# A change to a kernel

A Trainium2 kernel in Tile. Each change is traced through the code before it is run; then its result is given, and at the end why.

## The inputs

From the reference program:

~~~python
D_MODEL = 1024
BATCH = 1
SEQ = 128
DEPTH = 2
DEC_BATCH = 1
DEC_SEQ = 512
PAST_LEN = 128
GRID_W = 64
POOL_WINDOWS = (2, 4, 8, 16)
POOL_GROUPS = 4
POOL_CH = D_MODEL // 16
POOL_WIDTH = POOL_GROUPS * POOL_CH
FNET_HEADS = 4
FNET_CH = D_MODEL // 16
FNET_WIDTH = FNET_HEADS * FNET_CH
ATTN_HEADS = 4
QK_DIM = D_MODEL // 16
V_DIM = 2 * QK_DIM
Q_WIDTH = ATTN_HEADS * 2 * QK_DIM
ATTN_WIDTH = ATTN_HEADS * V_DIM
IN_WIDTH = POOL_WIDTH + FNET_WIDTH + 2 * Q_WIDTH + ATTN_WIDTH
MIX_WIDTH = POOL_WIDTH + FNET_WIDTH + ATTN_WIDTH
IN_SPLITS = (POOL_WIDTH, POOL_WIDTH + FNET_WIDTH, POOL_WIDTH + FNET_WIDTH + Q_WIDTH, POOL_WIDTH + FNET_WIDTH + 2 * Q_WIDTH)
D_FF = 2816
N_MOD = 9
ROPE_BASE = 10000.0
ROPE_AXIS_DIM = QK_DIM // 2
Q_BLOCK = 128
ATTN_SCALE = QK_DIM ** -0.5
EPS = 1e-6
kernel_name = 'hybrid_pool_fourier_diffattn_prefix_step'
_drawn_inputs = setup_inputs
def setup_inputs(seed: int = 0) -> dict:
    key = jax.random.key(seed)
    ks = jax.random.split(key, 25)
    def nrm(i, shape, s):
        return jax.random.normal(ks[i], shape, jnp.float32) * s
    return {
        'x_prompt': nrm(0, (BATCH, SEQ, D_MODEL), 1.0),
        'x_sample': nrm(1, (DEC_BATCH, DEC_SEQ, D_MODEL), 1.0),
        'cache_k': nrm(2, (DEC_BATCH, DEPTH, PAST_LEN, ATTN_HEADS, 2 * QK_DIM), 1.0),
        'cache_v': nrm(3, (DEC_BATCH, DEPTH, PAST_LEN, ATTN_HEADS, V_DIM), 1.0),
        'c': nrm(4, (DEC_BATCH, D_MODEL), 1.0),
        'c_ctx': nrm(5, (D_MODEL,), 1.0),
        'norm_g': 1.0 + nrm(6, (DEPTH, 3, D_MODEL), 0.1),
        'ada_w': nrm(7, (DEPTH, D_MODEL, N_MOD * D_MODEL), 0.5 * D_MODEL ** -0.5),
        'ada_b': nrm(8, (DEPTH, N_MOD * D_MODEL), 0.02),
        'ffn1_wi': nrm(9, (DEPTH, D_MODEL, 2 * D_FF), D_MODEL ** -0.5),
        'ffn1_wo': nrm(10, (DEPTH, D_FF, D_MODEL), D_FF ** -0.5),
        'ffn2_wi': nrm(11, (DEPTH, D_MODEL, 2 * D_FF), D_MODEL ** -0.5),
        'ffn2_wo': nrm(12, (DEPTH, D_FF, D_MODEL), D_FF ** -0.5),
        'w_in': nrm(13, (DEPTH, D_MODEL, IN_WIDTH), D_MODEL ** -0.5),
        'w_out': nrm(14, (DEPTH, MIX_WIDTH, D_MODEL), MIX_WIDTH ** -0.5),
        'q_norm_g': 1.0 + nrm(15, (DEPTH, QK_DIM), 0.1),
        'k_norm_g': 1.0 + nrm(16, (DEPTH, QK_DIM), 0.1),
        'lam_q1': nrm(17, (DEPTH, QK_DIM), 0.1),
        'lam_k1': nrm(18, (DEPTH, QK_DIM), 0.1),
        'lam_q2': nrm(19, (DEPTH, QK_DIM), 0.1),
        'lam_k2': nrm(20, (DEPTH, QK_DIM), 0.1),
        'attn_out_g': 1.0 + nrm(21, (DEPTH, V_DIM), 0.1),
        'pool_w': nrm(22, (DEPTH, POOL_GROUPS, POOL_CH, POOL_CH), POOL_CH ** -0.5),
        'pool_scale': 1.0 + nrm(23, (DEPTH, POOL_WIDTH), 0.1),
        'fnet_w': nrm(24, (DEPTH, FNET_HEADS, FNET_CH, FNET_CH), FNET_CH ** -0.5),
    }
def setup_inputs(seed=0):
    import zlib
    import numpy as np
    out = dict(_drawn_inputs(seed))
    spreads = {}
    factors = {'q_norm_g': 5.733,
     'lam_q1': 8.0,
     'lam_k1': 7.757,
     'lam_q2': 2.868,
     'lam_k2': 8.0,
     'attn_out_g': 2.683,
     'pool_scale': 2.994}
    for name, (base, spread) in spreads.items():
        noise = np.random.default_rng([zlib.crc32(name.encode()), seed]).standard_normal(out[name].shape)
        drawn = base * np.exp(spread * noise) if base else spread * noise
        out[name] = jnp.asarray(drawn.astype(out[name].dtype))
    for name, factor in factors.items():
        out[name] = (out[name] * factor).astype(out[name].dtype)
    return out
~~~

## The kernel

This version passes the check below. Parts that the changes do not touch are left out, as marked.

~~~python
import math
from collections import deque
import numpy as np
import concourse.bass as bass
import concourse.tile as tile
from concourse import mybir
from concourse.masks import make_identity
F32 = mybir.dt.float32
F32R = mybir.dt.float32r
I32 = mybir.dt.int32
AF = mybir.ActivationFunctionType
ALU = mybir.AluOpType
AX = mybir.AxisListType
D = 1024
L = 2
# ... lines 16 to 19 left out
NFF = DFF // 128
KD = D // 128
EPS = 1e-6
FFG = (4, 2, 4, 4, 4, 4)
FIRST = 4
SLOT = 2048
NSLOT = 8
USE = {
    "S2": ("B11", "D", True), "A22": ("X4", "D", False), "S5": ("B22", "C", True),
    "A11": ("X3", "C", False), "S1": ("X1", "A", True), "S7": ("X7", "A", False),
# ... lines 30 to 41 stand in the diff
)
NORM_KS = ((), (), (), ((0, 1), ()), ((2, 3), ()), ((4, 5), ()), ((6, 7), ()), ((), (0, 1)))
class Geo:
    def __init__(self, m, chunk):
# ... lines 46 to 49 left out
MIX, FFN = Geo(256, 128), Geo(320, 80)
CH = (slice(0, 64), slice(64, 128))
# ... lines 52 to 56 left out
    def __init__(self, key, units, src, prep=None, frees=(), n=512, early=False):
        self.key, self.units, self.src, self.prep, self.frees, self.n = key, units, src, prep, frees, n
        self.early, self.at = early, None
class Kernel:
    def __init__(self, tc, A):
        self.tc, self.nc, self.A = tc, tc.nc, A
    def slot(self, shape, dtype, name):
        i = self.freeslots.popleft()
        t = self.pool.tile(shape, dtype, name=name, tag=f"s{i}")
        return i, t
    def unslot(self, i):
        self.freeslots.append(i)
# ... lines 69 to 71 left out
    def psum(self, name="ps"):
        return self.pp.tile([128, 2, 512], F32, name=name, tag="ps")
    def part(self, ps, g):
        n = self.geo.n[g]
        return ps[:, 0, 512 - n :] if g == 0 else ps[:, 1, :n]
    def ffn_convs(self, f, u0):
        nc = self.nc
        out = []
        def conv(name, j, units, src, prep=None, frees=()):
# ... lines 81 to 90 left out
        for j in first:
            a = ab(j)[0]
            eng = nc.gpsimd if ("S5", j) in ON_POOL[f != (0, 0)] else nc.vector
# ... lines 94 to 97 left out
        def s6(r, eng=nc.vector):
            into(q(r[1], 0), q(r[1], 0), q(r[0], 0), ALU.subtract, eng)
        def s7(r, eng=nc.vector):
# ... lines 101 to 114 left out
        j0, ud = 0, u0 + 2 * NFF
        for name, j in ((name, j) for j in first for name in ("S1", "S7", "S6")):
            a, b = ab(j)
            if name == "S1":
                eng = nc.gpsimd if ("S1", j) in ON_POOL[f != (0, 0)] else nc.vector
# ... lines 120 to 124 left out
        for gi, gn in enumerate(FFG):
# ... lines 126 to 155 left out
        self.raws, self.rawfree, self.rawon = {}, deque(range(3)), set(range(3))
        self.ready, self.wready = {}, deque()
        self.open, self.wslots, self.now = None, 0, 0
    def w_dma(self):
        while self.loads and self.rawfree and self.loads[0] not in self.raws:
            u, i = self.loads.popleft(), self.rawfree.popleft()
            if i < 5:
                tag = f"raw{i}" if i < 3 else f"ada{4 - i}"
                raw = self.rawp.tile([128, 1024], F32, name="raw", tag=tag, bufs=1)[:]
            else:
                raw = self.scraw[:, i - 5, :]
            self.nc.sync.dma_start(
                out=raw, in_=self.A["w"][u * 131072 : u * 131072 + 131072].rearrange("(p n) -> p n", p=128)
            )
            self.raws[u] = (i, raw, self.now)
    def w_split(self, force=False):
# ... lines 172 to 185 left out
        if any(u not in self.raws for u in c.units):
# ... lines 187 to 210 left out
        src = c.src([self.raws[u][1] for u in c.units])
        nc.scalar.activation(hi, src, AF.Copy)
        nc.gpsimd.tensor_tensor(lo, src, hi.bitcast(F32), op=ALU.subtract)
# ... lines 214 to 222 left out
        if self.convs and self.convs[0].early and not self.hold:
            if all(u in self.raws and self.raws[u][2] + 2 <= self.now for u in self.convs[0].units):
                self.w_prep(self.convs[0])
        return True
    def w_prep(self, c):
        if c.prep:
            c.prep([self.raws[u][1] for u in c.units])
            c.prep, c.at = None, self.now
    def prep(self, key):
        c = next((c for c in self.convs if c.key == key), None)
        if c and all(u in self.raws for u in c.units):
# ... lines 234 to 244 stand in the diff
                assert not self.raw_busy(i)
                self.rawon.add(i)
                self.rawfree.append(i)
    def less_raws(self, ids):
        for i in ids:
            self.rawon.discard(i)
            if i in self.rawfree:
                self.rawfree.remove(i)
    def raw_busy(self, i):
        return any(r[0] == i for r in self.raws.values())
    def pump(self, cap=None, n=99):
        old = self.wcap
        self.wcap = old if cap is None else cap
        while n and self.w_split():
            n -= 1
        self.wcap = old
# ... lines 261 to 264 left out
    def w_done(self, rec):
        rec[2] += 1
        if rec[3] and rec[2] == rec[1]:
            self.wslots -= 1
            self.unslot(rec[0])
    def w_free(self, it):
        self.w_done(it[0])
    def block(self, key):
        while key not in self.ready:
            assert self.w_split(True), (key, self.convs[0].key)
# ... lines 275 to 347 stand in the diff
        elif s in (2, 8):
# ... lines 349 to 407 stand in the diff
    def mm3(self, out, w, x, start, stop):
        mm = self.nc.tensor.matmul
        mm(out, w[0], x[0], start=start, stop=False)
# ... lines 411 to 418 left out
        for _ in range(3):
# ... lines 420 to 428 left out
        for _ in range(3):
# ... lines 430 to 433 left out
    def split_store(self, hi, lo, src, scale=None):
        nc = self.nc
        if scale is None:
            nc.scalar.activation(hi, src, AF.Copy)
            nc.vector.tensor_tensor(lo, src, hi.bitcast(F32), op=ALU.subtract)
        else:
            nc.scalar.activation(hi, src, AF.Identity, scale=scale)
            nc.vector.scalar_tensor_tensor(
                out=lo, in0=src, scalar=scale, in1=hi.bitcast(F32), op0=ALU.mult, op1=ALU.subtract
            )
    def ntile(self, name, n):
# ... lines 445 to 451 stand in the diff
            self.acc_live += 1
            self.acc[g] = self.ntile("acc", self.geo.n[g])
            nc.scalar.activation(self.acc[g], xd, AF.Square)
# ... lines 455 to 461 stand in the diff
        m = self.geo.chunk
        n = self.geo.n[g] // m
        ps = self.psum("ss")
        for c in range(n):
            nc.tensor.matmul(
                ps[:m, 0, c : c + 1], self.acc[g][:, c * m : c * m + m], self.ones, start=True, stop=True,
            )
        v, y, a = (self.sp.tile([128, 4], F32, name=nm, tag=nm)[:m, :n] for nm in ("nv", "ny", "na"))
        nc.vector.tensor_scalar(
            out=v, in0=ps[:m, 0, :n], scalar1=1.0 / D, scalar2=EPS, op0=ALU.mult, op1=ALU.add
        )
        self.rsqrt(v, y, a)
        self.rtok[g] = y
        self.acc_live -= 1
# ... lines 476 to 478 left out
        ps = self.psum("bc")
# ... lines 480 to 490 left out
        for c0, c1, cond in pieces or self.geo.pieces[g]:
# ... lines 492 to 499 left out
        for c0, c1, cond in pieces or self.geo.pieces[g]:
# ... lines 501 to 511 left out
        for c0, c1, cond in pieces:
# ... lines 513 to 529 left out
            t = self.pool.tile([128, 3, 1280], F32, name="hf", tag="big16")
# ... lines 531 to 534 left out
                self.pool.tile([128, 1280], F32, name="hf", tag=f"big{i}2")[:] for i in range(2)
            ]
    def hf_ks(self, l, s, g, ks):
        for k in ks:
            t = self.hf[g][k // 4][:, k % 4 * 320 : k % 4 * 320 + 320]
            self.norm_scaled(l, s, g, k, t)
            self.norm_shift(l, s, g, k, t, t)
# ... lines 542 to 546 left out
    def x_lo(self, name, src):
        hi, lo = self.X[name]
        self.nc.vector.tensor_tensor(lo, src, hi.bitcast(F32), op=ALU.subtract)
    def hf_second(self, l, s, step):
        nc = self.nc
        if step == 0:
            self.norm_ss(1)
        elif step == 1:
            self.norm_bc(1)
            self.hf, self.X = [None, None], {}
            self.hf_tile(1)
            self.xop("B11", "H2")
            self.xop("X4", "H3")
        elif step == 2:
            self.hf_ks(l, s, 1, (0, 1))
        elif step == 3:
            self.hf_ks(l, s, 1, (2, 3))
            self.x_hi("B11", self.hf[1][0])
        elif step == 4:
            self.hf_ks(l, s, 1, (4, 5))
            self.x_lo("B11", self.hf[1][0])
        elif step == 5:
            self.hf_ks(l, s, 1, (6, 7))
    def proj(self, ps, wt, g):
        w = wt[:].rearrange("p two (k m) -> p two k m", k=KD)
        c = slice(*self.geo.half[g])
        self.now += 2
        for k in range(KD):
            self.mm3(
                self.part(ps, g), (w[:, 0, k, :], w[:, 1, k, :]), (self.hk(0, k)[:, c], self.hk(1, k)[:, c]),
                k == 0, k == KD - 1,
            )
    def cut(self, pair):
# ... lines 580 to 588 stand in the diff
                in1=self.x[:, d, c0:c1], op0=ALU.mult, op1=ALU.add,
            )
    def down_evac(self, l, s, d, g, ps, nxt):
        o, e = self.geo.half[g]
        self.x_add(l, s, d, ps, self.geo.pieces[g], o)
        if nxt is None:
            self.nc.sync.dma_start(out=self.A["yt"][d * 128 : (d + 1) * 128, o:e], in_=self.x[:, d, o:e])
        elif self.geo is MIX or g:
            self.sq_acc(g, d)
# ... lines 598 to 604 left out
    def down(self, l, s, pieces, nxt, get, free, ahead, rest=None):
        n = len(pieces)
        self.geo = MIX if nxt is not None and nxt[1] == 1 else FFN
        if self.geo is FFN:
            self.wcap = 8
        for g in (1, 0):
            pss = {}
            for d, ks in self.late(n, ahead) if g else [(d, range(n)) for d in range(KD)]:
                self.now += 1
                w = get(d)
                if d not in pss:
                    pss[d] = self.psum()
                ps = pss[d]
                for k in ks:
                    self.mm3(self.part(ps, g), w(k), pieces[k](g), k == 0, k == n - 1)
# ... lines 620 to 633 stand in the diff
                    self.pump(n=2)
                if g == 0:
                    if nxt is not None and nxt[1] == 1:
                        if d == 1:
                            self.ada_second(False)
# ... lines 639 to 645 stand in the diff
                            self.new_h()
                            self.norm_ss(1)
                        elif d == 2:
                            self.norm_bc(1)
                        elif d > 2:
                            self.norm_ks(*nxt, 1, NORM_KS[d][0], 1)
                            self.norm_ks(*nxt, 1, NORM_KS[d][1], 0)
                    elif nxt is not None:
                        self.hf_second(*nxt, d)
                    if nxt is None or nxt[1] == 1 or d < 6:
                        self.pump()
    def down_part(self, l, s, pieces, get, free=None, ds=range(KD), ahead=0):
        n = len(pieces)
        pss = {}
        for d, ks in self.late(n, ahead) if ahead else [(d, range(n)) for d in ds]:
# ... lines 661 to 665 left out
            for g in (1, 0):
                for k in ks:
                    self.mm3(self.part(ps, g), w(k), pieces[k](g), k == 0, k == n - 1)
# ... lines 669 to 672 left out
            m = 512 - self.geo.n[0]
            flat = ps[:].rearrange("p a b -> p (a b)")[:, m : m + NT]
            self.x_add(l, s, d, flat, ((0, NLAT, 0), (NLAT, NT, 1)), 0)
# ... lines 676 to 686 stand in the diff
        x0, x1 = self.X[x]
        for i, (w, v) in enumerate(((w0, x0), (w1, x0), (w0, x1))):
            for k in range(4):
# ... lines 690 to 694 left out
    def ffn(self, l, s, gate, nxt):
        nc = self.nc
        f = (l, s // 2)
        self.geo = FFN
# ... lines 699 to 701 left out
        tt, add, sub, mul = nc.vector.tensor_tensor, ALU.add, ALU.subtract, ALU.mult
# ... lines 703 to 723 left out
        def banks(p, names):
            t = self.psum()
            for i, n in enumerate(names):
                p[n] = t[:, i, :320]
        def step(p, name, now=None, pump=99):
# ... lines 729 to 761 left out
        def first():
            self.hold = True
            ps = [new(0), new(1)] + [{"j": j, "neg": True, "early": True} for j in (2, 3)]
            for p, ab in zip(ps[2:], (("y", "t"), ("acc", "sq"))):
                p["a"], p["b"] = (self.nb[n][:, :NT] for n in ab)
            def st(name, j, now=None, pump=0):
                if name == "S2":
                    banks(ps[j], "DC")
                elif name in ("S1", "S6"):
                    banks(ps[j], "A" if name == "S1" else "E")
# ... lines 772 to 780 stand in the diff
                self.norm_ss(0)
            self.prep((f, "S5", 2))
            self.prep((f, "S5", 3))
            self.x_lo("X4", self.x4)
            self.pump(n=4)
            st("S2", 2)
            self.norm_bc(0)
            self.hf_tile(0)
            b2 = self.hf[0]
# ... lines 790 to 820 left out
            Q = self.pool.tile([128, 3, 1280], F32R, name="Q", tag="big16")
# ... lines 822 to 832 left out
            pairs = av(FFG[0])
# ... lines 834 to 861 left out
            self.pump()
            st("S7", 3)
            if l == s == 0:
                self.ada_tick()
            end()
            last("S6", 3)
            self.pump()
            end()
            self.hold = False
            self.pump()
            if self.ada_todo:
                self.less_raws((4, 5, 6))
                self.ada_stop = False
# ... lines 875 to 904 stand in the diff
            n = len(pieces)
            per = 4 // n
            def get(d):
                _, hi, lo = self.block((f, "D", (gi, d // per)))
                o = d % per * n * 128
                return lambda k: tuple(w[:, o + k * 128 : o + k * 128 + 128] for w in (hi, lo))
            def free(d):
                if d % per == per - 1:
                    self.block_free((f, "D", (gi, d // per)))
            if gi < len(FFG) - 1:
                self.down_part(l, gate, pieces, get, free, ahead=2 if n == 4 else 3)
            else:
                if s == 0:
# ... lines 918 to 925 stand in the diff
                for v in vslots:
                    self.unslot(v)
            j0 += gn
    def mix_consts(self, l):
        nc, A = self.nc, self.A
        t = self.pool.tile([128, 2048], F32, name="mixc", tag="sc")
# ... lines 932 to 950 left out
        ps = self.psum("cwps")
# ... lines 952 to 958 left out
    def pool_windows(self, pp, inv):
        nc = self.nc
        steps = []
        def add(out, a, b, op):
            steps.append(lambda: nc.gpsimd.tensor_tensor(out(), a(), b(), op=op))
        for i in range(2):
            p = pp[i]
            bufs = {}
            def buf(n, bufs=bufs):
                if n not in bufs:
                    bufs[n] = self.tp.tile([128, PADW], F32, name="win", tag="tb")
                return bufs[n]
            src = lambda i=i: pp[i]
            lo, hi = 0, PADW
            for n, (a, b) in enumerate(((1, 0), (1, 1), (2, 2), (4, 4))[: 2 + 2 * i]):
# ... lines 974 to 979 left out
                src = lambda n=n, buf=buf: buf(n % 2)
# ... lines 981 to 991 left out
    def qk_chain(self, ps, t, i, hp, out):
        nc = self.nc
        f3 = lambda ap: ap.rearrange("p (h d) -> p h d", d=64)
        src, o3 = f3(ps), f3(out)
        sq = self.ntile("sq", 256)
# ... lines 997 to 999 left out
            t2 = self.ntile("sq", 256)
# ... lines 1001 to 1012 left out
    def qk_scale(self, i, hp, ts, ahead=2):
# ... lines 1014 to 1026 left out
        def scale():
            for t in ts:
# ... lines 1029 to 1034 left out
                self.wait.append((self.tick + ahead, hp, t, u))
        self.defer.append((self.tick + 2, scale))
    def flush(self, ps, every=False):
# ... lines 1038 to 1042 left out
        while ready():
            todo = []
            while ready() and len(todo) < (1 if self.wait[0][1] else 2):
                todo.append(self.wait.popleft()[1:])
# ... lines 1047 to 1061 left out
        for c, dst, src in ops:
            nc.scalar.activation(dst[CH[c]], src, AF.Copy)
        for c, dst, src in ops:
# ... lines 1065 to 1101 left out
        ps = self.psum("qk")
# ... lines 1103 to 1106 left out
    def v_tile(self, w, t, hp):
        ps = self.psum("v")
        self.seg_tile(ps, w, t)
        self.flush(ps, t == 1)
        assert all(e[1:3] != (hp, t) for e in self.wait), (self.tick, hp, t, [e[:3] for e in self.wait])
# ... lines 1112 to 1114 left out
    def kqv_start(self, l, hp):
        nc, A = self.nc, self.A
# ... lines 1117 to 1157 left out
    def softmax(self, n, hp, t, h, ss, sums):
# ... lines 1159 to 1163 left out
        nb = self.sp.tile([128, 2], F32, name="nb", tag="nb")
# ... lines 1165 to 1193 left out
        ps = self.psum("to")
# ... lines 1195 to 1219 left out
        junk = self.ntile("t", 128)
# ... lines 1221 to 1230 left out
        on = self.ntile("y", 256)
        nc.gpsimd.tensor_tensor(f3(on), f3(self.oS), r.unsqueeze(2).to_broadcast([128, 2, 128]), op=ALU.mult)
        self.fin.append((n, hp, t, on))
    def out_T(self, ps):
        _, hp, t, on = self.fin.popleft()
# ... lines 1236 to 1246 left out
    def mixing(self, l, nxt):
        nc, A = self.nc, self.A
# ... lines 1249 to 1251 left out
        self.wait, self.defer, self.fin, self.outs, self.tick = deque(), deque(), deque(), deque(), 0
        self.kb = [self.pool.tile([128, 2 * NT], F32R, name="kb", tag=f"big{c}2") for c in range(2)]
        self.kx = [
            self.rawp.tile([128, 1024], F32R, name="kx", tag=f"ada{i}", bufs=1) for i in range(2)
# ... lines 1256 to 1258 left out
        self.wait.append((4, 0, -1, cks[0]))
# ... lines 1260 to 1298 left out
        self.wait.append((self.tick + 1, 1, -1, cks[1]))
# ... lines 1300 to 1319 left out
        st = {}
# ... lines 1321 to 1396 left out
        def y_unit(c):
# ... lines 1398 to 1411 left out
            slot, y = self.slot([128, SLOT], F32, "y")
# ... lines 1413 to 1435 left out
        def part(ds):
# ... lines 1437 to 1456 left out
        for n in range(len(steps) + 1):
            if n < len(steps):
                hp, t, h = steps[n]
                if h == 0:
                    state[hp, t] = self.sp.tile([128, 4], F32, name="sums", tag="sums")
                sums = state[hp, t][:, 2 * h : 2 * h + 2]
# ... lines 1463 to 1497 left out
        def get(d):
            while 8 * len(its) < 6 * d + 6:
                its.append(self.w_get())
# ... lines 1501 to 1504 left out
        def free(d):
            while 8 * len(done) + 8 <= 6 * d + 6:
                done.append(self.w_free(its[len(done)]))
        self.more_raws((3, 4, 5, 6))
# ... lines 1509 to 1527 stand in the diff
                t = cp.tile(shape, F32, name=f"{nm}{l}")
# ... lines 1529 to 1535 stand in the diff
        gao = cp.tile([128, L], F32, name="gao")
        self.gao = [gao[:, l : l + 1] for l in range(L)]
        nc.sync.dma_start(out=gao[:], in_=A["gao"])
        self.lam = self.pool.tile([128, L, 4, 64], F32, name="lam", tag="big06")
        nc.sync.dma_start(out=self.lam[:], in_=A["lam"].partition_broadcast(128))
        self.lsum = cp.tile([128, L, 2], F32, name="lsum")
        self.nlams = cp.tile([128, L], F32, name="nlam")
# ... lines 1543 to 1551 left out
    def lam_exp(self, l):
# ... lines 1553 to 1555 left out
        nc.vector.scalar_tensor_tensor(
            out=self.nlams[:, l : l + 1], in0=self.lsum[:, l, 1:2], scalar=-init, in1=self.lsum[:, l, 0:1],
            op0=ALU.add, op1=ALU.subtract,
        )
        nc.vector.tensor_scalar(
            out=self.gao[l], in0=self.gao[l], scalar1=1.0 - init, scalar2=None, op0=ALU.mult
        )
# ... lines 1563 to 1667 stand in the diff
        self.stream()
# ... lines 1669 to 1681 stand in the diff
            tc.tile_pool(name="rawp", bufs=1) as self.rawp,
            tc.tile_pool(name="tp", bufs=2) as self.tp,
            tc.tile_pool(name="sp", bufs=4) as self.sp,
            tc.tile_pool(name="pp", bufs=4, space=bass.MemoryType.PSUM) as self.pp,
            tc.manual_schedule(),
        ):
            self.nb = {n: self.cp.tile([128, 768], F32, name=n) for n in ("acc", "sq", "t", "y")}
            self.nturn = dict.fromkeys(self.nb, 1)
            self.consts()
            self.start()
            for l in range(L):
                self.ffn(l, 0, 2, (l, 1))
# ... lines 1694 to 1700 stand in the diff
    f = np.float32
    a = {k: np.asarray(v) for k, v in inp.items()}
# ... lines 1703 to 1712 stand in the diff
    m["gao"] = a["attn_out_g"].T
    m["lam"] = np.stack([a["lam_q1"], a["lam_k1"], a["lam_q2"], a["lam_k2"]], 1)
    m["ck"] = a["cache_k"][0].reshape(L, 128, 512)
    m["cv"] = a["cache_v"][0].reshape(L, 128, 512)
    def swap(g):
        return g.reshape(L, 2, 2, 16)[:, :, ::-1].reshape(L, 64)
# ... lines 1719 to 1729 left out
    parts = []
    for l in range(L):
        def ffn(wi, wo):
# ... lines 1733 to 1735 left out
            j0 = 0
# ... lines 1737 to 1765 left out
    row = np.repeat(np.arange(rows, dtype=f), 64)
# ... lines 1767 to 1794 left out
def kernel(**inputs):
# ... lines 1796 to 1799 left out
    A = {}
    for name, v in arrays.items():
        A[name] = nc.dram_tensor(f"in_{name}", v.shape, F32, kind="ExternalInput").ap()
    for name, shape in _OUTS.items():
        A[name] = nc.dram_tensor(f"out_{name}", shape, F32, kind="ExternalOutput").ap()
# ... lines 1805 to 1808 left out
    yt = got["out_yt"]
# ... lines 1810 to 1814 left out
~~~

## The check

Each version is built for the chip and then run in the instruction-level simulator with its race detector on. The run must end, and the outputs must be finite and agree with the reference within bounds. A version can fail by a data race, a semaphore race, a deadlock, NaN or inf, wrong values, a read of memory that it has not written, or a refusal by the build. The simulator fills memory that was never written with NaN and refuses most reads of bytes that still belong to an earlier tile. Tile gives a tile its slot at its first write; tiles of one tag take their slots in the order in which the code first writes them, while other ready work may be reordered; a deadlock over slots is found when the kernel is built. The race detector takes semaphore waits and drains, with what follows from them, as order. Queue order serves between TensorE's matmuls and transposes, except in the row-tile case below; on another engine it does not order a compute instruction's write after an earlier compute instruction's read, whatever the distance. It also counts as data races, when nothing orders them, two engines on one PSUM bank and 32-partition quadrant, reads included; two matmuls from different row tiles of one tiling mode into one bank and quadrant; and two Pool instructions in which different Q7 cores both read or both write the same 16 partitions, the cores being counted from each operand's start partition. A wait on an engine's compute instruction covers its earlier compute instructions. Most reads of SBUF or PSUM bytes last written under another tensor's name are refused, padding included.

## Change 1, to the kernel above

~~~diff
--- before.py
+++ after.py
@@ -30,12 +30,7 @@
     "S6": ("X6", "E", True),
 }
 PADW = 672
-PLAN = {
-    2: ("", "q", "v", "q", "", "q", "", "q"),
-    4: ("q", "vq", "q", "vq", "q", "vq", "q", "q"),
-    "mix": ("Q", "vQ", "Q", "vQ", "Q", "", "", ""),
-}
-MORE = ((1, 0), (5, 0), (5, 1))
+ADA_AT = (1, 5)
 ON_POOL = (
     (("S1", 0), ("S1", 1), "X7", "X6"),
     (("S1", 0), ("S1", 1), "X6", ("S5", 2), ("S5", 3)),
@@ -234,11 +229,10 @@
             self.w_prep(c)
     def more_raws(self, ids):
         if 4 in ids:
-            assert not self.ada_raw and self.ada_half is None
-            self.ada_lent = True
+            assert not self.ada_raw and not self.ada_two
             self.ada_free.clear()
         if 5 in ids:
-            self.sc = None
+            self.sc_lent = True
             self.scraw = self.pool.tile([128, 2, 1024], F32, name="scraw", tag="sc")
         for i in ids:
             if i not in self.rawon:
@@ -275,73 +269,56 @@
         return self.ready[key]
     def block_free(self, key):
         self.w_done(self.ready.pop(key)[0])
-    def ada_dma(self):
-        l, n = self.ada_todo.popleft()
-        tag = self.ada_free.popleft()
-        raw = (self.pool if tag == "big12" else self.rawp).tile([128, 1024], F32, name="ada", tag=tag, bufs=1)
-        self.nc.sync.dma_start(out=raw[:], in_=self.A["adat"][l, n])
-        self.ada_raw.append((l, n, raw[:], tag, self.now))
     def ada_load(self):
         while self.ada_todo and self.ada_free and not self.ada_stop:
-            self.ada_dma()
-    def ada_compute(self):
-        self.ada_rest()
-        l, n, w, tag, _ = self.ada_raw.popleft()
-        self.ada_dot(l, n, w, 0)
-        self.ada_half = (l, n, w, tag)
+            l, n = self.ada_todo.popleft()
+            buf = self.ada_free.popleft()
+            src = self.A["adat"][l, n : n + 2]
+            if buf == "sc":
+                t = self.pool.tile([128, 2, 1024], F32, name="ada", tag="sc")
+                self.nc.sync.dma_start(out=t[:], in_=src.rearrange("n p k -> p n k"))
+                w = [t[:, i, :] for i in range(2)]
+            else:
+                w = []
+                for i, (pool, tag) in enumerate(((self.rawp, "ada0"), (self.pool, "big12"))):
+                    t = pool.tile([128, 1024], F32, name="ada", tag=tag, bufs=1)
+                    self.nc.sync.dma_start(out=t[:], in_=src[i])
+                    w.append(t[:])
+            self.ada_raw.append((l, n, w, buf, self.now))
+    def ada_burst(self, pairs):
+        nc = self.nc
+        units = [w for _, _, ws in pairs for w in ws]
+        parts = 4 // len(units)
+        ps = self.psum("ada")
+        n = KD // parts
+        for i in range(n):
+            for q in range(4):
+                k = q % parts * n + i
+                nc.tensor.matmul(
+                    ps[32 * q : 32 * q + 32, 0, :128], self.scP[:, k, :],
+                    units[q // parts][:, k * 128 : k * 128 + 128], start=(i == 0), stop=(i == n - 1),
+                )
+        row = self.sp.tile([128, 128], F32, name="arow", tag="arow", bufs=1)
+        nc.scalar.copy(row[:], ps[:, 0, :128])
+        self.ada_half = ([(l, n) for l, n, _ in pairs], parts, ps, row)
     def ada_rest(self):
-        if self.ada_half is not None:
-            l, n, w, tag = self.ada_half
-            self.ada_dot(l, n, w, 1)
-            self.finish_mod(l, n)
-            self.ada_done(tag)
-            self.ada_half = None
-            self.ada_load()
-    def ada_done(self, tag):
-        if tag == "ada0" or self.ada_two:
-            self.ada_free.append(tag)
-    def ada_slow(self):
-        nc = self.nc
-        if self.ada_late is None:
-            if not self.ada_raw or self.ada_raw[0][4] + 2 > self.now:
-                return
-            l, n, w, tag, _ = self.ada_raw.popleft()
-            part = self.sp.tile([128, 2, 2], F32, name="apart", tag="apart", bufs=1)
-            todo = deque()
-            for j in range(2):
-                c = slice(512 * j, 512 * j + 512)
-                for cond, out in enumerate((self.nb["yt"[j]][:, :512], w[:, c])):
-                    todo.append((out, w[:, c], self.sc[:, cond, c], part[:, j, cond : cond + 1]))
-            self.ada_late = (l, n, tag, part, todo, deque())
-        l, n, tag, part, todo, sums = self.ada_late
-        if sums:
-            out, s = sums.popleft()
-            nc.scalar.activation(out, out, AF.Identity, accum_out=s)
-        if todo:
-            out, w, c, s = todo.popleft()
-            nc.gpsimd.tensor_tensor(out, w, c, op=ALU.mult)
-            sums.append((out, s))
-        elif not sums:
-            nc.vector.tensor_tensor(self.modraw[l][:, n, :], part[:, 0, :], part[:, 1, :], op=ALU.add)
-            self.finish_mod(l, n)
-            self.ada_done(tag)
-            self.ada_late = None
-    def ada_flush(self):
-        self.ada_rest()
-        while self.ada_late is not None:
-            self.ada_slow()
-    def ada_dot(self, l, n, w, cond):
-        junk = self.tp.tile([128, PADW], F32, name="junk", tag="tb").bitcast(mybir.dt.bfloat16)[:, :1024]
-        self.nc.vector.scalar_tensor_tensor(
-            out=junk, in0=w, scalar=1.0, in1=self.sc[:, cond, :],
-            op0=ALU.mult, op1=ALU.mult, accum_out=self.modraw[l][:, n, cond : cond + 1],
-        )
-    def finish_mod(self, l, n, m=1):
+        if self.ada_half is None:
+            return
+        nc = self.nc
+        pairs, parts, ps, row = self.ada_half
+        nc.tensor.transpose(ps[:, 1, :128], row[:], self.ident[:])
+        t = ps[:, 1, :128].rearrange("p (u s c) -> p u s c", s=parts, c=32)
+        for i, (l, n) in enumerate(pairs):
+            sl = slice(n, n + 2)
+            for j in range(parts):
+                b = self.modv[l][:, sl, :] if j else self.adab[l][:, sl].unsqueeze(2).to_broadcast([128, 2, 2])
+                nc.vector.tensor_tensor(self.modv[l][:, sl, :], t[:, 2 * i : 2 * i + 2, j, :2], b, op=ALU.add)
+            self.finish_mod(l, n, 2)
+        self.ada_half = None
+    def finish_mod(self, l, n, m):
         nc = self.nc
         sl, s = slice(n, n + m), n // 8
         out = self.modv[l][:, sl, :]
-        b = self.adab[l][:, sl].unsqueeze(2).to_broadcast([128, m, 2])
-        nc.vector.tensor_tensor(out, self.modraw[l][:, sl, :], b, op=ALU.add)
         if s % 3 == 1:
             g = self.ng[l][:, s // 3, n % 8 : n % 8 + m].unsqueeze(2).to_broadcast([128, m, 2])
             nc.vector.scalar_tensor_tensor(out=out, in0=out, scalar=1.0, in1=g, op0=ALU.add, op1=ALU.mult)
@@ -349,59 +326,32 @@
             nc.vector.tensor_scalar(out=out, in0=out, scalar1=0.5, scalar2=None, op0=ALU.mult)
         self.modset.update((l, i) for i in range(n, n + m))
     def ada_second(self, on):
+        if not on:
+            self.ada_rest()
+            while "two" in [r[3] for r in self.ada_raw]:
+                self.now += 4
+                self.ada_tick()
+                self.ada_rest()
+            if "two" in self.ada_free:
+                self.ada_free.remove("two")
         self.ada_two = on
-        tags = [t for *_, t, _ in self.ada_raw] + list(self.ada_free)
-        if on and "big12" not in tags:
-            self.ada_free.append("big12")
-        if not on:
-            while "big12" in [t for *_, t, _ in self.ada_raw]:
-                self.ada_compute()
-                self.ada_flush()
-            self.ada_flush()
-            if "big12" in self.ada_free:
-                self.ada_free.remove("big12")
-    def ada_tick(self, how="v"):
-        if not self.ada_todo and not self.ada_raw and self.ada_late is None and self.ada_half is None:
-            return
+    def ada_tick(self):
         self.ada_rest()
-        if self.sc is None:
-            if not self.raw_busy(5) and not self.raw_busy(6) and 5 not in self.rawon:
-                self.sc_in()
-            return
-        if self.ada_lent and 4 not in self.rawon and not self.raw_busy(4):
-            self.ada_lent = False
-            self.ada_free.append("ada0")
-        if self.sc_raw is not None:
-            if self.sc_raw + 3 > self.now:
-                return
-            self.nc.scalar.activation(self.sc[:], self.sc[:], AF.Silu)
-            self.sc_raw = None
-        if how == "Q":
-            if self.ada_late is not None:
-                self.ada_slow()
-        elif how == "q":
-            self.ada_slow()
-        elif self.ada_raw and (self.ada_raw[0][4] + 3 <= self.now or not self.ada_free):
-            self.ada_compute()
+        if self.sc_lent and not any(i in self.rawon or self.raw_busy(i) for i in (5, 6)):
+            self.sc_lent = False
+            self.ada_free.append("sc")
+        if self.ada_two and "two" not in self.ada_free and not any(r[3] == "two" for r in self.ada_raw):
+            if 4 not in self.rawon and not self.raw_busy(4):
+                self.ada_free.append("two")
+        pairs = []
+        while self.ada_raw and len(pairs) < 2 and self.ada_raw[0][4] + 4 <= self.now:
+            l, n, w, buf, _ = self.ada_raw.popleft()
+            pairs.append((l, n, w))
+            if buf == "sc" or self.ada_two:
+                self.ada_free.append(buf)
+        if pairs:
+            self.ada_burst(pairs)
         self.ada_load()
-    def sc_in(self):
-        self.sc = self.pool.tile([128, 2, 1024], F32, name="sc", tag="sc")
-        self.nc.sync.dma_start(out=self.sc[:], in_=self.A["cc"].partition_broadcast(128))
-        self.sc_raw = self.now
-    def first_sc(self):
-        nc = self.nc
-        row = self.rawp.tile([128, 1024], F32, name="ada", tag="ada0", bufs=1)[:2]
-        nc.sync.dma_start(out=row, in_=self.A["cc"])
-        nc.scalar.activation(row, row, AF.Silu)
-        self.sc = self.pool.tile([128, 2, 1024], F32, name="sc", tag="sc")
-        for cond in range(2):
-            ps = self.psum("sc")
-            for j in range(2):
-                nc.tensor.matmul(
-                    ps[:, j, :], self.ident[:2, cond : cond + 1].to_broadcast([2, 128]),
-                    row[:, j * 512 : j * 512 + 512], start=True, stop=True,
-                )
-            nc.scalar.copy(self.sc[:, cond, :].rearrange("p (j n) -> p j n", j=2), ps[:])
     def mod(self, l, s, d, cond):
         assert (l, 8 * s + d) in self.modset, (l, s, d)
         return self.modv[l][:, 8 * s + d, cond : cond + 1]
@@ -445,7 +395,7 @@
         self.nturn[name] ^= 1
         o = 384 * self.nturn[name]
         return self.nb[name][:, o : o + n]
-    def sq_acc(self, g, d):
+    def sq_acc(self, g, d, eng=None):
         nc = self.nc
         xd = self.x[:, d, slice(*self.geo.half[g])]
         if d == 0:
@@ -455,7 +405,7 @@
         else:
             sq = self.ntile("sq", self.geo.n[g])
             nc.scalar.activation(sq, xd, AF.Square)
-            eng = nc.vector if self.geo is FFN and g == 0 and d > 4 else nc.gpsimd
+            eng = eng or (nc.vector if self.geo is FFN and g == 0 and d > 4 else nc.gpsimd)
             eng.tensor_tensor(self.acc[g], sq, self.acc[g], op=ALU.add)
     def norm_ss(self, g):
         nc = self.nc
@@ -580,9 +530,9 @@
         return lambda g: tuple(t[:, slice(*self.geo.half[g])] for t in pair)
     def x_add(self, l, s, d, ps, pieces, o):
         while (l, 8 * s + d) not in self.modset:
-            self.now += 1
-            self.ada_flush()
+            self.now += 2
             self.ada_tick()
+            self.ada_rest()
         for c0, c1, cond in pieces:
             self.nc.vector.scalar_tensor_tensor(
                 out=self.x[:, d, c0:c1], in0=ps[:, c0 - o : c1 - o], scalar=self.mod(l, s, d, cond),
@@ -620,14 +570,13 @@
                 if ks[-1] != n - 1:
                     continue
                 if g == d == 0:
-                    self.ada_flush()
+                    self.ada_rest()
                 if g == 0:
                     free(d)
                 self.down_evac(l, s, d, g, self.part(ps, g), nxt)
                 self.ada_rest()
-                if g == 1 and self.geo is MIX:
-                    for how in PLAN["mix"][d]:
-                        self.ada_tick(how)
+                if g == 1 and self.geo is MIX and d in ADA_AT:
+                    self.ada_tick()
                 if rest is not None and g == 1 and d == 2:
                     rest()
                 if g == 1 and self.geo is FFN:
@@ -639,7 +588,7 @@
                             while self.ada_raw or self.ada_todo:
                                 self.now += 2
                                 self.ada_tick()
-                            self.ada_flush()
+                            self.ada_rest()
                             self.mix_consts(nxt[0])
                             self.kqv = []
                             self.cks = [self.kqv_start(nxt[0], hp) for hp in range(2)]
@@ -676,11 +625,8 @@
             self.ada_rest()
             if free:
                 self.pump()
-                plan = PLAN[n]
-                if (l, 8 * s + KD - 1) not in self.modset:
-                    plan = ["v"] * 8
-                for how in plan[d]:
-                    self.ada_tick(how)
+                if d in ADA_AT or (l, 8 * s + KD - 1) not in self.modset:
+                    self.ada_tick()
     def prod(self, key, x, out, start):
         mm = self.nc.tensor.matmul
         _, w0, w1 = self.block(key)
@@ -772,9 +718,12 @@
                 step(ps[j], name, now, pump)
             def last(name, j):
                 st(name, j, lambda: finish(ps[j], pairs[j]))
-            st("S2", 0)
+            for j in range(2):
+                st("S2", j)
+                if self.hooks:
+                    self.hooks.pop(0)()
+                    self.pump(n=2)
             b1 = self.hf[1]
-            st("S2", 1)
             tt(self.x4, b1[1], b1[0], op=sub)
             self.x_hi("X4", self.x4)
             if self.rtok[0] is None:
@@ -875,30 +824,26 @@
             return pairs
         j0 = 0
         for gi, gn in enumerate(FFG):
-            if gi == len(FFG) - 1:
-                self.ada_two = s == 0
             pairs = first() if gi == 0 else None
             for j in range(FIRST if gi == 0 else j0, j0 + gn):
                 p = new(j)
                 if s and j == NFF - 2:
                     self.ada_stop = True
-                banks(p, "DA")
-                banks(p, "CE")
+                banks(p, "DC")
+                banks(p, "AE")
                 step(p, "S2")
                 end(1)
                 step(p, "S5")
                 end()
                 step(p, "A22")
-                self.ada_tick("q")
-                if l == s == 0 and (gi, j - j0) in MORE:
-                    self.ada_tick()
+                self.ada_tick()
                 step(p, "A11")
                 step(p, "S1")
-                self.ada_tick()
+                if l == s == 0:
+                    self.ada_tick()
                 step(p, "S6")
                 if pairs is None:
                     pairs = av(gn)
-                self.ada_tick("q")
                 step(p, "S7", lambda: finish(p, pairs[j - j0]))
             end()
             pieces = [self.cut(p) for p in pairs]
@@ -918,8 +863,10 @@
                     self.less_raws((3,))
                 else:
                     self.ada_second(False)
-                    self.ada_flush()
-                    assert not self.ada_raw
+                    while self.ada_raw:
+                        self.now += 4
+                        self.ada_tick()
+                    self.ada_rest()
                     if nxt is not None:
                         self.more_raws((3, 4, 5, 6))
                 self.down(l, gate, pieces, nxt, get, free, 2)
@@ -1509,19 +1456,21 @@
         self.down(l, 5, pieces, nxt, get, free, 0, rest)
     def consts(self):
         nc, A, cp = self.nc, self.A, self.cp
-        self.scT = cp.tile([128, KD, 2], F32, name="scT")
-        nc.sync.dma_start(out=self.scT[:], in_=A["ccT"])
-        nc.scalar.activation(self.scT[:], self.scT[:], AF.Silu)
+        scT = self.sp.tile([128, KD, 2], F32, name="scT", tag="scT", bufs=1)
+        nc.sync.dma_start(out=scT[:], in_=A["ccT"])
+        self.scP = cp.tile([128, KD, 32], F32, name="scP")
+        nc.gpsimd.memset(self.scP[:], 0.0)
+        nc.scalar.activation(self.scP[:, :, :2], scT[:], AF.Silu)
         self.qs = cp.tile([128, 3, 128], F32R, name="qs")
         self.ones = cp.tile([128, 2], F32, name="ones")
         nc.gpsimd.memset(self.ones[:], 1.0)
         self.ones, self.junk = self.ones[:, :1], self.ones[:, 1:]
         self.ident = cp.tile([128, 128], F32, name="ident")
         make_identity(nc, self.ident)
-        self.modraw, self.modv, self.adab, self.ng, self.psc = [], [], [], [], []
+        self.modv, self.adab, self.ng, self.psc = [], [], [], []
         for l in range(L):
             for lst, src, nm, shape in (
-                (self.modraw, None, "modraw", [128, 72, 2]), (self.modv, None, "modv", [128, 72, 2]),
+                (self.modv, None, "modv", [128, 72, 2]),
                 (self.adab, "adab", "adab", [128, 72]), (self.ng, "ng", "ng", [128, 3, KD]),
                 (self.psc, "psc", "psc", [128, 2]),
             ):
@@ -1529,7 +1478,6 @@
                 if src:
                     nc.scalar.dma_start(out=t[:], in_=A[src][l])
                 lst.append(t)
-        self.first_sc()
     def consts2(self):
         nc, A, cp = self.nc, self.A, self.cp
         self.rq = cp.tile([128, 5, 8], F32, name="rq")
@@ -1563,105 +1511,57 @@
     def start(self):
         nc, A = self.nc, self.A
         self.x = self.pool.tile([128, KD, NT], F32, name="x", tag="x")
-        ada = [self.slot([128, 2, 1024], F32, "ada") for _ in range(4)]
-        nat = [self.slot([128, 2, 1024], F32, "nat") for _ in range(4)]
-        row = self.psum("row")
-        def ada_in(j):
-            nc.sync.dma_start(out=ada[j][1][:], in_=A["adat"][0, 2 * j : 2 * j + 2].rearrange("n p k -> p n k"))
-        def nat_in(j):
-            nc.sync.dma_start(
-                out=nat[j][1][:], in_=A["nat"][2 * j : 2 * j + 2].rearrange("k p n -> p k n")
-            )
+        ada = {}
+        def ada_in(n):
+            i, t = self.slot([128, 2, 1024], F32, "ada")
+            nc.sync.dma_start(out=t[:], in_=A["adat"][0, n : n + 2].rearrange("n p k -> p n k"))
+            ada[n] = i, [t[:, j, :] for j in range(2)]
         def x_in(j):
             nc.sync.dma_start(
                 out=self.x[:, 4 * j : 4 * j + 4, :],
                 in_=A["xt"][512 * j : 512 * j + 512, :].rearrange("(d p) n -> p d n", p=128),
             )
-        ada_in(0)
-        nat_in(0)
+        def burst(d):
+            ns = (8 + d, d)
+            self.ada_burst([(0, n, ada[n][1]) for n in ns])
+            for n in ns:
+                self.unslot(ada.pop(n)[0])
         x_in(0)
-        ada_in(1)
         x_in(1)
-        nat_in(1)
-        ada_in(2)
-        nat_in(2)
-        nat_in(3)
-        ada_in(3)
-        self.consts2()
+        for d in (0, 2):
+            ada_in(8 + d)
+            ada_in(d)
+        self.w_dma()
+        for d in (4, 6):
+            ada_in(8 + d)
+            ada_in(d)
         self.more_raws((3,))
         self.w_dma()
+        self.consts2()
+        self.ada_load()
         self.geo = FFN
-        def sq(ds):
-            for d in ds:
-                for g in (1, 0):
-                    self.sq_acc(g, d)
-        def dot(k):
-            for cond in range(2):
-                self.ada_dot(0, k, ada[k // 2][1][:, k % 2, :], cond)
-            self.finish_mod(0, k)
-        def dot_slow(k):
-            w = ada[k // 2][1][:, k % 2, :]
-            t = self.pool.tile([128, 1024], F32, name="junk", tag=("big12", "big02")[k % 2])[:]
-            for cond, out in enumerate((t, w)):
-                nc.gpsimd.tensor_tensor(out, w, self.sc[:, cond, :], op=ALU.mult)
-            def sums():
-                for cond, out in enumerate((t, w)):
-                    nc.scalar.activation(
-                        out, out, AF.Identity, accum_out=self.modraw[0][:, k, cond : cond + 1]
-                    )
-            return sums
-        def row_k(k):
-            for c in range(2):
-                nc.tensor.matmul(
-                    row[:2, c, :], self.scT[:, k, :], nat[k // 2][1][:, k % 2, c * 512 : c * 512 + 512],
-                    start=(k == 0), stop=(k == KD - 1),
-                )
-        for k in range(4):
-            row_k(k)
-            dot(k)
-            sq((2 * k, 2 * k + 1))
-            if k % 2:
-                self.unslot(ada[k // 2][0])
-                self.unslot(nat[k // 2][0])
-        sums5 = dot_slow(5)
+        for d in range(KD):
+            for g in (1, 0):
+                self.sq_acc(g, d, nc.vector)
+        burst(0)
+        self.ada_rest()
         self.norm_ss(1)
-        self.norm_ss(0)
-        sums5()
-        dot(4)
-        for k in range(4, KD):
-            row_k(k)
-        srow = self.rawp.tile([128, 1024], F32, name="ada", tag="ada0", bufs=1)[:2].rearrange("p (c n) -> p c n", c=2)
-        nc.scalar.copy(srow, row[:2])
+        burst(2)
+        self.ada_rest()
         self.hf_second(0, 0, 1)
-        col = self.psum("col")
-        for d in range(KD):
-            nc.tensor.matmul(
-                col[:, 0, 2 * d : 2 * d + 2], srow[:, d // 4, (d % 4) * 128 : (d % 4) * 128 + 128],
-                self.ident[:2, :2], start=True, stop=True,
-            )
-        sums6 = dot_slow(6)
-        sums6()
-        dot(7)
-        for i in (2, 3):
-            self.unslot(nat[i][0])
-        self.unslot(ada[2][0])
-        nc.vector.tensor_copy(
-            self.modraw[0][:, 8:16, :], col[:, 0, :16].rearrange("p (d c) -> p d c", c=2)
-        )
-        self.finish_mod(0, 8, 8)
         self.wcap = 8
         self.now += 2
-        self.pump(n=4)
+        self.pump(n=1)
         self.hf_second(0, 0, 2)
+        self.hf_second(0, 0, 3)
         self.now += 2
-        self.pump(n=2)
-        self.hf_second(0, 0, 3)
-        self.finish_mod(0, 5, 2)
-        self.unslot(ada[3][0])
-        for i in range(4, 8):
-            self.now += 2
-            self.pump(n=2)
-            self.hf_second(0, 0, i)
+        self.pump(n=3)
+        self.x_lo("B11", self.hf[1][0])
+        def more(d):
+            burst(d)
+            self.ada_rest()
+            self.hf_ks(0, 0, 1, (d, d + 1))
+        self.hooks = [lambda d=d: more(d) for d in (4, 6)]
         self.lam_dots()
     def run(self):
         nc, A, tc = self.nc, self.A, self.tc
@@ -1669,13 +1569,11 @@
         self.wcap = 8
         self.freeslots = deque(range(NSLOT))
         self.acc, self.rstd, self.rtok = [None, None], [None, None], [None, None]
-        self.ada_todo = deque((0, 8 * s + d) for s in (2, 4, 3, 5, 7, 6, 8) for d in range(8))
-        self.ada_raw = deque()
+        self.ada_todo = deque((0, 8 * s + d) for s in (2, 4, 3, 5, 7, 6, 8) for d in range(0, 8, 2))
+        self.ada_raw, self.ada_half = deque(), None
         self.modset, self.acc_live = set(), 0
-        self.sc_raw = None
-        self.ada_stop = self.ada_lent = False
-        self.sc = self.ada_late = self.ada_half = None
-        self.ada_free, self.ada_two = deque(["ada0"]), False
+        self.ada_stop = self.sc_lent = self.ada_two = False
+        self.ada_free, self.hooks = deque(["sc"]), []
         with (
             tc.tile_pool(name="cp", bufs=1) as self.cp,
             tc.tile_pool(name="pool", bufs=1) as self.pool,
@@ -1694,7 +1592,7 @@
                 self.mixing(l, (l, 2))
                 if l + 1 < L:
                     self.ada_todo.extend(
-                        (l + 1, 8 * s + d) for s in (1, 0, 2, 4, 3, 5, 7, 6, 8) for d in range(8)
+                        (l + 1, 8 * s + d) for s in (1, 0, 2, 4, 3, 5, 7, 6, 8) for d in range(0, 8, 2)
                     )
                 self.ffn(l, 2, 8, (l + 1, 0) if l + 1 < L else None)
 def pack(inp):
@@ -1703,10 +1601,8 @@
     m = {}
     m["xt"] = np.concatenate([a["x_sample"][0], a["x_prompt"][0]], 0).T
     cc = np.stack([a["c"][0], a["c_ctx"]])
-    m["cc"] = cc
     m["ccT"] = cc.reshape(2, KD, 128).transpose(2, 1, 0)
-    m["adat"] = a["ada_w"].transpose(0, 2, 1).reshape(L, 72, 128, D)
-    m["nat"] = a["ada_w"][0][:, D : 2 * D].reshape(KD, 128, D)
+    m["adat"] = a["ada_w"].reshape(L, KD, 128, 72, 128).transpose(0, 3, 2, 1, 4).reshape(L, 72, 128, D)
     m["adab"] = a["ada_b"].reshape(L, 72, 128).transpose(0, 2, 1)
     m["ng"] = a["norm_g"].reshape(L, 3, KD, 128).transpose(0, 3, 1, 2)
     m["psc"] = a["pool_scale"].reshape(L, 2, 128).transpose(0, 2, 1)
~~~

### Trace

1. Hunks in order.
- `PLAN`, `MORE` go, `ADA_AT = (1, 5)` comes.
- `more_raws` sets `sc_lent` and asserts `not self.ada_two`.
- The dot-product path becomes `ada_burst` (tag "ps", 4 bufs of 2 banks; tile `arow`) and `ada_rest` (transpose into bank 1, adds into `modv`). Loads use buffer "sc", or "two" = `ada0` plus `big12`, two units each.
- `ada_second`, `ada_tick`: ages of 4, up to two pairs per tick.
- `sc_in`, `first_sc` go; `sq_acc` gains `eng`; `x_add`, `down`, `down_part` tick differently.
- `first` runs hooks; banks regroup to DC and AE.
- `consts`: `scP`. `start` is rewritten on 8 slots. `run`: `ada_todo` in steps of 2. `pack`: new `adat` layout.

2. Is `ada_burst` arithmetically right? With two pairs, 4 units, `parts`=1, n=8: q=0..3 takes units[q] and k=0..7. With one pair, `parts`=2, n=4: q=1 takes units[0], k=4..7; q=3 takes units[1], k=4..7. `adat` is now [L,72,p,k,c], so `units[..][:, k*128:...]` holds input row k*128+p and output column c. `ccT` gives [p,k,cond], the same row order. The transposed column is 32q+cond, matching "(u s c)". The values agree.

3. Do four interleaved groups in one bank clear each other? Outputs are `ps[32*q:32*q+32, 0, :128]`: a quadrant each. The Trainium skill's PSUM page says `first_mm` clears per bank and written quadrant, so each `start` touches its own group. K is 128 in all, so the row tile is one. The M of 32 comes from `scP[:, k, :]`, zeroed by `memset` before Silu writes `:2`, so rows 2..31 are zero rather than NaN. `row` is a 4-byte PSUM read by ScalarE, and the transpose writes bank 1. VectorE takes one PSUM input per add (`t`), the other being SBUF. All legal.

4. Does holding `ps` from burst to rest exhaust the 4 slots? In the loop, first writes run DC_j, ada_j, AE_j, DC_{j+1}: four. The `ada_rest` at the end of the next `step` frees ada_j. In `down_part` the largest `ahead` is 3; 3 plus the held one is 4, and `ada_rest` follows the first finished d. At l=s=0 the first burst is rested before the second tick takes its slot. No fifth tile is needed on the printed lines.

5. `start`: eight `ada_in` take all 8 slots. `burst(0)` and `burst(2)` free 4; `pump(n=1)` and `pump(n=3)` make at most 4 splits. Hook 4 frees 2 before `pump(n=2)`, hook 6 again. Slots suffice even at one per split. `hf_ks` (0,1) and (2,3) need units 0..3 and 8..11, all finished. `x_hi`, `x_lo` of B11 read `hf[1][0]`, which holds k=0..3. `st("S2", 1)` uses B11 too; `b1[1]` is read only after both hooks. `rtok[0]` is None, so `norm_ss(0)` runs in `first`, where the usual block runs it. That holds.

6. Space: modraw leaves 2 x 576 = 1152 B and apart about 16 B; scP adds 1024 B and arow 512 B, scT moves pools. Growth is near 370 B; the total cannot be formed from the printed lines.

7. Who takes back raw buffers 4, 5, 6? `mixing` ends with `more_raws((3, 4, 5, 6))`, and ffn s=2 does so again before its `down`. They are given up only by `if self.ada_todo: self.less_raws((4, 5, 6))` at the end of `first`; line 918 drops only 3. So ffn(1,0) needs `ada_todo` non-empty after ffn(0,2). Does it stay so?

8. Before ffn(0,2), `ada_todo` gets 9 x 4 = 36 entries. Ticks while loads are allowed: j=4..19 gives 16 (`ada_stop` is set at j=20), and five `down_part` calls at d=1 and d=5 give 10: 26 ticks. With "sc" and "two" both in play, each tick pops two pairs of age 4 and `ada_load` refills both. Ages: d=1 to d=5 spans four visits; one j spans seven products. The `now` steps of `step` and `down_part` are left out, but at 1 each the age is met.

9. First tick with both back: loads 2. Middle: after the ninth such tick, at least 18 loads. After the eighteenth, all 36 loads: `ada_todo` is empty with ticks still left. With "sc" alone it would be at most 26 loads and at least 10 would remain. Is "two" active at s=2? The call `ada_second(True)` is in a left-out part. The s=2 branch calls `ada_second(False)`, and the removed `self.ada_two = s == 0` turned it off there at the last group, which points to it being on.

10. The removed code was slower: about 16 + 15 "v" computations plus a dozen slow ones, well short of 72 units, so it never emptied the list here. That explains why the guard was safe before.

11. Consequence with an empty list: ffn(1,0) keeps 4, 5, 6 in `rawon`. In `down` at g=0, d=1 both loops fall through and `mix_consts(1)` makes a tile of tag "sc", one slot, while `self.scraw` is the old tile of that tag and `w_dma` still writes `self.scraw[:, i - 5, :]` later. `mixc` waits for the release of scraw, which depends on later accesses, and these sit behind `mixc` and its readers in program order. `mixing` also takes `kx` on ada0 and ada1 while raw 4 still uses ada0, a second such cycle.

12. Remaining places: `ada_second(False)` can refill "two" while looping, but ends when `ada_todo` does; at s=2 `ada_stop` stops loads. At s=0, l=0 the list is non-empty in `first`, so "sc" is not lent. `x_add` advances `now` by 2 until the unit arrives.

13. The burst arithmetic and PSUM use close. The most likely fault is the faster consumption emptying `ada_todo` in ffn(0,2), so the loaned "sc" buffer is never returned before `mixc` wants its slot: a cycle over slots. It depends on left-out `now` steps and on where "two" is enabled. The forecast is a deadlock, with moderate confidence.

Verdict before the run: it deadlocks (chance of passing: 46 in 100).

### Result

The version deadlocked.

~~~text
DeadlockException: Deadlock detected!
Tile mixc_18055 (needed by I-18056, InstDMACopy from kernel.py::884) is waiting for a slot of tag 'sc' of pool 'pool' (bufs=1); all of that tag's slots are held by scraw_13540.
If the tiles on a line above must be live at the same time, raise bufs= for their tag or give some of them another tag.
  line 1701, in kernel: with tile.TileContext(nc) as tc:
~~~

## Trying a fix

Steps 7 to 11 found this fault: `mixc_18055` is likely layer 1's `mix_consts` tile, and `scraw_13540` the "sc" loan that ffn(1, 0) never returns. The guard must return buffers 4, 5 and 6 whenever mixing follows, even with `ada_todo` empty.

~~~diff
--- before.py
+++ after.py
@@ -819,5 +819,5 @@
             self.hold = False
             self.pump()
-            if self.ada_todo:
+            if s == 0 or self.ada_todo:
                 self.less_raws((4, 5, 6))
                 self.ada_stop = False
~~~

Raw buffers 4, 5 and 6 now leave the stream at the end of `first` in every ffn before mixing, so `scraw` and `ada0` should have no later access than `mixc` and `kx`. After `first`, ffn(1, 0) then streams through buffers 0 to 3 up to its last group, as ffn(0, 0) already does. The build stopped at this deadlock, so later slots, races and the values of the new `ada_burst` remain untested, which is the main risk. Chance of passing: 74 in 100.

The patched version passed the check.

The run confirms that returning buffers 4, 5 and 6 in ffn(1, 0) removes the deadlock, and the new burst code passes the simulator, though not run on a chip. The patch cures the fault, at the price of three weight buffers for the rest of that ffn. That `w_split` does not hand a dropped buffer out again rests on left-out lines. "The guard must return" claims more than the run shows: whether widening the later `self.less_raws((3,))` to all four would also end the use of `scraw` before `mixc` is untested.

## Why change 1 failed

A tile of a one-slot tag can be written only after every use of the holder, uses later in program order included, so no use of the holder may wait behind the new tile. The check's slot rule and the build's message fit this. Before the change, the slower path left units in `ada_todo`, so the guard was true and the stream had stopped using the loaned tile before `mix_consts`.

On a chip. The build stops while the instructions are being ordered, so no program exists and nothing reaches a chip.

The trace in hindsight. The forecast of a deadlock was right. Steps 7, 9 and 11 decided it. Step 10 is false in "16 + 15": the `PLAN` rows give 3 "v" ticks for each of four groups of 4 and 1 for the group of 2, so 13. With 68 slow ticks at five per unit, about 42 units stay below 72, and its conclusion holds. Steps 8 and 9 guessed the left-out `now` steps and where "two" is enabled; the message does not print the emptied list, but the patched version, whose condition differs only for an empty list at s = 0, bears it out. The `kx` cycle of step 11 is not shown by any run; the patched version returns raw 4 too. Step 12 is right that "sc" is not lent at l = s = 0, but not because the list is non-empty: only `more_raws` with 5 lends it, and `start` calls it with 3 alone.

To carry over. When a change makes a work list drain faster, check every guard that uses the list's being non-empty as the signal to give back a borrowed buffer, above all before another tile of that one-slot tag.
